# A change to a kernel

A Trainium2 kernel in Tile for eight cores. Each change is traced through the code before it is run; then its result is given, and at the end why.

## The reference

~~~python
import jax, jax.numpy as jnp
from jax import lax
import numpy as np
D_MODEL = 1024
BATCH = 1
SEQ = 512
DEPTH = 2
CHUNK = 64
D_MIX = D_MODEL
D_CONV = D_MIX // 2
D_POOL = D_MIX - D_CONV
CONV_HEADS = 8
CONV_WIDTH = 31
POOL_WINDOWS = (2, 4, 8, 16)
N_POOL_GROUPS = len(POOL_WINDOWS)
POOL_GROUP = D_POOL // N_POOL_GROUPS
D_IN = 2 * D_CONV + D_POOL
PEER_HEADS = 8
N_KEYS = 128
N_EXPERTS = N_KEYS * N_KEYS
D_KEY = 256
D_HALF = D_KEY // 2
PEER_TOPK = 16
PEER_BLOCK = 128
EPS = 1e-6
kernel_name = "hybrid_conv_pool_peer_encoder"
def rmsnorm(x, g):
    xf = x.astype(jnp.float32)
    y = xf * lax.rsqrt(jnp.mean(xf * xf, axis=-1, keepdims=True) + EPS)
    return (y * g.astype(jnp.float32)).astype(x.dtype)
def modulate(h, shift, scale):
    return h * (1 + scale[:, None, :]) + shift[:, None, :]
def conv_mixer(z_val, z_gate, w_dw, b_dw, ln_g, ln_b):
    u = z_val * jax.nn.sigmoid(z_gate)
    y = lax.conv_general_dilated(
        u, w_dw[:, None, :], window_strides=(1,),
        padding=[(CONV_WIDTH - 1, 0)],
        dimension_numbers=("NWC", "WIO", "NWC"),
        feature_group_count=D_CONV) + b_dw
    yf = y.astype(jnp.float32)
    mu = jnp.mean(yf, axis=-1, keepdims=True)
    var = jnp.mean(jnp.square(yf - mu), axis=-1, keepdims=True)
    yn = (yf - mu) * lax.rsqrt(var + EPS) * ln_g.astype(jnp.float32) + ln_b.astype(jnp.float32)
    return jax.nn.silu(yn).astype(z_val.dtype)
def pool_mixer(z, w_grp, b_grp, scale):
    B, S, _ = z.shape
    zf = z.astype(jnp.float32)
    cs = jnp.cumsum(zf, axis=1)
    t1 = jnp.arange(1, S + 1, dtype=jnp.float32)[None, :, None]
    outs = []
    for g, w in enumerate(POOL_WINDOWS):
        sl = slice(g * POOL_GROUP, (g + 1) * POOL_GROUP)
        csg = cs[:, :, sl]
        lagged = jnp.pad(csg, ((0, 0), (w, 0), (0, 0)))[:, :S]
        cnt = jnp.minimum(t1, float(w))
        outs.append((csg - lagged) / cnt - zf[:, :, sl])
    p = jnp.concatenate(outs, axis=-1).astype(z.dtype).reshape(B, S, N_POOL_GROUPS, POOL_GROUP)
    y = jnp.einsum("bsgc,gcd->bsgd", p, w_grp) + b_grp
    return y.reshape(B, S, D_POOL) * scale
def peer(h, w_q, sub_keys, u_tab, v_tab):
    B, S, D = h.shape
    T = B * S
    hf = h.reshape(T, D)
    q = (hf @ w_q).reshape(T, PEER_HEADS, 2, D_HALF)
    s = jnp.einsum("thpd,hpkd->thpk", q, sub_keys).astype(jnp.float32)
    top_v, top_i = lax.top_k(s, PEER_TOPK)
    comb = (top_v[:, :, 0, :, None] + top_v[:, :, 1, None, :]).reshape(
        T, PEER_HEADS, PEER_TOPK * PEER_TOPK)
    best_v, best_j = lax.top_k(comb, PEER_TOPK)
    i1 = jnp.take_along_axis(top_i[:, :, 0], best_j // PEER_TOPK, axis=-1)
    i2 = jnp.take_along_axis(top_i[:, :, 1], best_j % PEER_TOPK, axis=-1)
    idx = (i1 * N_KEYS + i2).astype(jnp.int32)
    gate = jax.nn.softmax(best_v, axis=-1).astype(h.dtype)
    M = PEER_HEADS * PEER_TOPK
    nb = T // PEER_BLOCK
    xs = hf.reshape(nb, PEER_BLOCK, D)
    ids = idx.reshape(nb, PEER_BLOCK, M)
    gs = gate.reshape(nb, PEER_BLOCK, M)
    def block(args):
        xb, ib, gb = args
        a = jnp.einsum("tmd,td->tm", u_tab[ib], xb)
        wgt = gb * jax.nn.gelu(a, approximate=False)
        return jnp.einsum("tm,tmd->td", wgt, v_tab[ib])
    y = lax.map(block, (xs, ids, gs))
    return y.reshape(B, S, D)
def setup_float32(seed: int = 0) -> dict:
    key = jax.random.key(0)
    ks = jax.random.split(key, 24)
    f32 = jnp.float32
    D = D_MODEL
    def nrm(k, shape, scale):
        return jax.random.normal(k, shape, f32) * scale
    return {
        "x": nrm(ks[0], (BATCH, SEQ, D), 1.0),
        "c": nrm(ks[1], (BATCH, D), 1.0),
        "w_ada": nrm(ks[2], (DEPTH, D, 6 * D), 0.5 * D ** -0.5),
        "b_ada": nrm(ks[3], (DEPTH, 6 * D), 0.02),
        "norm1_g": 1.0 + nrm(ks[4], (DEPTH, D), 0.05),
        "norm2_g": 1.0 + nrm(ks[5], (DEPTH, D), 0.05),
        "w_in": nrm(ks[6], (DEPTH, D, D_IN), D ** -0.5),
        "w_out": nrm(ks[7], (DEPTH, D_MIX, D), D_MIX ** -0.5),
        "conv_w": nrm(ks[8], (DEPTH, CONV_WIDTH, D_CONV), CONV_WIDTH ** -0.5),
        "conv_b": nrm(ks[9], (DEPTH, D_CONV), 0.02),
        "conv_ln_g": 1.0 + nrm(ks[10], (DEPTH, D_CONV), 0.05),
        "conv_ln_b": nrm(ks[11], (DEPTH, D_CONV), 0.02),
        "pool_w": nrm(ks[12], (DEPTH, N_POOL_GROUPS, POOL_GROUP, POOL_GROUP), POOL_GROUP ** -0.5),
        "pool_b": nrm(ks[13], (DEPTH, N_POOL_GROUPS, POOL_GROUP), 0.02),
        "pool_scale": 1.0 + nrm(ks[14], (DEPTH, D_POOL), 0.1),
        "peer_wq": nrm(ks[15], (DEPTH, D, PEER_HEADS * D_KEY), D ** -0.5),
        "peer_keys": nrm(ks[16], (DEPTH, PEER_HEADS, 2, N_KEYS, D_HALF), D_HALF ** -0.5),
        "peer_u": nrm(ks[17], (DEPTH, N_EXPERTS, D), D ** -0.5),
        "peer_v": nrm(ks[18], (DEPTH, N_EXPERTS, D), (PEER_HEADS * PEER_TOPK) ** -0.5),
        "final_g": 1.0 + nrm(ks[19], (D,), 0.05),
    }
def reference_float32(x, c, w_ada, b_ada, norm1_g, norm2_g, w_in, w_out, conv_w, conv_b,
              conv_ln_g, conv_ln_b, pool_w, pool_b, pool_scale, peer_wq, peer_keys,
              peer_u, peer_v, final_g):
    cond = jax.nn.silu(c)
    for l in range(DEPTH):
        mod = cond @ w_ada[l] + b_ada[l]
        sh1, sc1, g1, sh2, sc2, g2 = jnp.split(mod, 6, axis=-1)
        h = modulate(rmsnorm(x, norm1_g[l]), sh1, sc1)
        z = h @ w_in[l]
        ya = conv_mixer(z[..., :D_CONV], z[..., D_CONV:2 * D_CONV],
                        conv_w[l], conv_b[l], conv_ln_g[l], conv_ln_b[l])
        yb = pool_mixer(z[..., 2 * D_CONV:], pool_w[l], pool_b[l], pool_scale[l])
        mix = jnp.concatenate([ya, yb], axis=-1) @ w_out[l]
        x = x + g1[:, None, :] * mix
        h = modulate(rmsnorm(x, norm2_g[l]), sh2, sc2)
        x = x + g2[:, None, :] * peer(h, peer_wq[l], peer_keys[l], peer_u[l], peer_v[l])
    return rmsnorm(x, final_g)
_drawn_inputs = setup_float32
def setup_float32(seed=0):
    import zlib
    import numpy as np
    out = dict(_drawn_inputs(seed))
    spreads = {}
    factors = {'norm1_g': 3.355,
     'norm2_g': 8.0,
     'conv_b': 8.0,
     'conv_ln_g': 5.498,
     'conv_ln_b': 8.0,
     'pool_b': 8.0,
     'peer_wq': 2.858,
     'peer_keys': 2.828,
     'peer_u': 3.158,
     'peer_v': 2.842}
    for name, (base, spread) in spreads.items():
        noise = np.random.default_rng([zlib.crc32(name.encode()), seed]).standard_normal(out[name].shape)
        drawn = base * np.exp(spread * noise) if base else spread * noise
        out[name] = __import__('jax').numpy.asarray(drawn.astype(out[name].dtype))
    for name, factor in factors.items():
        out[name] = (out[name] * factor).astype(out[name].dtype)
    return out
def setup_inputs():
    return {k: jnp.asarray(v).astype(jnp.bfloat16) for k, v in setup_float32(0).items()}
def reference(**inputs):
    out = reference_float32(**{k: v.astype(jnp.float32) for k, v in inputs.items()})
    return jax.tree.map(lambda v: v.astype(jnp.bfloat16), out)
~~~

## The kernel

This version passes the check below. Parts that the changes do not touch are left out, as marked.

~~~python
from contextlib import contextmanager
import numpy as np
import concourse.bass as bass
from concourse import mybir
from concourse.kernels.custom_comms.mesh import tile_mesh_allgather_device, tile_mesh_alltoall_device
AF = mybir.ActivationFunctionType
ALU = mybir.AluOpType
AX = mybir.AxisListType
F32 = mybir.dt.float32
BF = mybir.dt.bfloat16
F16 = mybir.dt.float16
U32 = mybir.dt.uint32
I32 = mybir.dt.int32
GROUPS = [list(range(8))]
EPS = 1e-6
LAG = 2
CORES = ("core_a", "core_b", "hbm")
def input_shard_spec():
    return {
        "w_ada": (None, None, CORES),
        "b_ada": (None, CORES),
        "conv_w": (None, None, CORES),
# ... lines 23 to 29 left out
def _core_table():
    t = np.zeros((8, 128, 24), np.float32)
    for r in range(8):
        g = r // 2
        w = 2 << g
        t[r, :, 0:4] = [1.0, float(g >= 1), float(g >= 2), float(g >= 3)]
        t[r, :, 4] = 1.0 / w
        t[r, :, 8:24] = 1.0 / np.minimum(np.arange(16) + 1.0, float(w))
    return t.reshape(8 * 128, 24)
def kernel(tc, ins, outs):
    nc = tc.nc
    P = nc.gpsimd
    out = outs[0]
    with tc.sbuf_pool(name="sb", bufs=1) as sb, tc.psum_pool(name="ps", bufs=1) as ps:
        def st(shape, dt, name, tag=None, bufs=None):
            kw = {}
            if tag is not None:
                kw["tag"] = tag
            if bufs is not None:
                kw["bufs"] = bufs
            return sb.tile(shape, dt, name=name, **kw)
        def pt(shape, dt, name, tag, bufs):
            return ps.tile(shape, dt, name=name, tag=tag, bufs=bufs)
        def gather(o, i, pat="R p f -> S p R f"):
            tile_mesh_allgather_device(tc, o, i, pat, replica_groups=GROUPS)
        def a2a(o, i):
            tile_mesh_alltoall_device(tc, o, i, replica_groups=GROUPS)
        def after(a, b):
            info = mybir.DependencyInfo(mybir.DependencyClass.NoSync, mybir.DependencyReason.DATA)
            tc.add_manual_dep(a.ins, b.ins.name, info, reason="order")
        class Ordered:
            def __init__(self):
                self.prev = None
            def _next(self, i):
                if self.prev is not None:
                    after(i, self.prev)
                self.prev = i
                return i
            def matmul(self, *a, **k):
                return self._next(nc.tensor.matmul(*a, **k))
            def transpose(self, *a, **k):
                return self._next(nc.tensor.transpose(*a, **k))
        T = Ordered()
        class Gated:
            def __init__(self, eng):
                self.eng = eng
                self.behind = []
            def __getattr__(self, name):
                f = getattr(self.eng, name)
                def call(*a, **k):
                    i = f(*a, **k)
                    for b in self.behind:
                        after(i, b)
                    return i
                return call
        V, S = Gated(nc.vector), Gated(nc.scalar)
        @contextmanager
        def gate(v, s=None):
            V.behind.append(v)
            if s is not None:
                S.behind.append(s)
            yield
            V.behind.pop()
            if s is not None:
                S.behind.pop()
        def hold(ap):
            w = nc.sync.dma_start(out=seen[0:1, 127:128], in_=ap.bitcast(BF))
            after(w, loads_i[-1])
            loads_i.append(w)
        loads = []
        seen = st([1, 128], BF, "seen")
        def load(dst, src):
            i = nc.sync.dma_start(out=dst, in_=src)
            if loads_i:
                after(i, loads_i[-1])
            if len(loads) >= LAG:
                info = mybir.DependencyInfo(mybir.DependencyClass.Sync, mybir.DependencyReason.DATA)
                tc.add_manual_dep(i.ins, loads[-LAG].ins.name, info, reason="pace")
            loads_i.append(i)
            loads.append(i)
        loads_i = []
        table = nc.inline_tensor(_core_table())
# ... lines 112 to 123 left out
        def load_wada(l):
            wada[l] = []
            n = 2 if l == 0 else 4
            for h in range(n):
                k = 8 // n
                w = st([128, k, 768], BF, f"wada{l}{h}", tag="aw" if l == 0 else "u", bufs=3)
                load(w[:], ins["w_ada"][l, 128 * k * h:128 * k * (h + 1), :].rearrange("(k p) n -> p k n", p=128))
                wada[l] += [w[:, i] for i in range(k)]
# ... lines 132 to 141 left out
        def load_small():
            nc.sync.dma_start(out=coret[:], in_=table[bass.ds(pid * 128, 128), :])
            for h in range(2):
                nc.sync.dma_start(out=rows[R_LG:R_LG + 16, 64 * h:64 * h + 64], in_=ins["conv_ln_g"].rearrange("l (b p) -> (l b) p", p=64))
                nc.sync.dma_start(out=rows[R_LB:R_LB + 16, 64 * h:64 * h + 64], in_=ins["conv_ln_b"].rearrange("l (b p) -> (l b) p", p=64))
            nc.sync.dma_start(out=rows[R_CB:R_CB + 2, 0:64], in_=ins["conv_b"][:, :])
            nc.sync.dma_start(out=rows[R_PB:R_PB + 2, 0:64], in_=ins["pool_b"].rearrange("l g p -> l (g p)"))
            nc.sync.dma_start(out=rows[R_PS:R_PS + 2, 0:64], in_=ins["pool_scale"][:, :])
            nc.sync.dma_start(out=rows[R_N2:R_N2 + 16, :], in_=ins["norm2_g"].rearrange("l (b p) -> (l b) p", p=128))
            nc.sync.dma_start(out=rows[R_FG:R_FG + 8, :], in_=ins["final_g"].rearrange("(b p) -> b p", p=128))
            for h in range(2):
                nc.sync.dma_start(out=cws[1][0:31, 64 * h:64 * h + 64], in_=ins["conv_w"][1])
# ... lines 154 to 173 left out
        P.iota(iotak[:], pattern=[[1, 16], [0, 16]], base=0, channel_multiplier=0, allow_small_or_imprecise_dtypes=True)
        xps = pt([128, 1024], BF, "xps", "pT", 1)
        for b in range(8):
            T.transpose(xps[:, 64 * b:64 * b + 64], xin[:, 128 * b:128 * b + 128], idb[0:64, 0:64])
        xv = xps[:, 0:512].rearrange("p (b t) -> p b t", t=64)
        xs = {}
        for c in range(2):
            xs[0, c] = st([128, 8, 32], F32, f"xT{c}", tag="x", bufs=4)
            V.tensor_copy(out=xs[0, c][:], in_=xv[:, :, 32 * c:32 * c + 32])
        vps = pt([128, 512], BF, "vps", "pG", 1)
        T.transpose(vps[:, 0:64], rowa[:], idb[0:64, 0:64])
        veca = st([128, 64], F32, "veca")
        V.tensor_copy(out=veca[:], in_=vps[:, 0:64])
        vec = st([128, 128], F32, "vec")
        def late_vecs():
            vp2 = pt([128, 512], BF, "vp2", "pG", 1)
            T.transpose(vp2[:, 0:128], rows[:], idb[:])
            V.tensor_copy(out=vec[:], in_=vp2[:, 0:128])
# ... lines 192 to 201 left out
        def make_mod(l):
            mp = pt([128, 512], F32, f"mp{l}", "pX", 2)
            for k in range(8):
                for cb in range(6):
# ... lines 206 to 214 left out
            mg = st([128, 8, 6], F32, f"mg{l}")
            made[l] = m6
            yield
            gather(mg[:], m6[:])
            mods[l] = m = st([128, 48], F32, f"mod{l}")
            src = mg[:].rearrange("p a b -> p (a b)")
            V.scalar_tensor_tensor(out=m[:, 8:16], in0=src[:, 8:16], scalar=1.0, in1=veca[:, R_N1 + 8 * l:R_N1 + 8 * l + 8], op0=ALU.add, op1=ALU.mult)
            V.tensor_copy(out=m[:, 0:8], in_=src[:, 0:8])
            yield src
        def finish_mod(l, src):
            m = mods[l]
            V.tensor_copy(out=m[:, 24:32], in_=src[:, 24:32])
            V.tensor_copy(out=m[:, 40:48], in_=src[:, 40:48])
            V.scalar_tensor_tensor(out=m[:, 32:40], in0=src[:, 32:40], scalar=1.0, in1=vec[:, R_N2 + 8 * l:R_N2 + 8 * l + 8], op0=ALU.add, op1=ALU.mult)
            V.tensor_scalar(out=m[:, 16:24], in0=src[:, 16:24], scalar1=0.5, scalar2=None, op0=ALU.mult)
        taps = {}
        def mix_taps(l):
            cps = pt([128, 1024], BF, f"cps{l}", "pT", 1)
            T.transpose(cps[:, 0:32], cws[l][:], idb[0:32, 0:32])
            cwt = st([128, 32], BF, f"cwt{l}", tag="cwt", bufs=2)
            V.tensor_scalar(out=cwt[:], in0=cps[:, 0:32], scalar1=0.5, scalar2=None, op0=ALU.mult)
            dg = st([128, 32, 64], BF, f"dg{l}", tag="dg", bufs=1)
            P.tensor_tensor(out=dg[:], in0=id2[:].unsqueeze(1).broadcast_to([128, 32, 64]), in1=cwt[:].unsqueeze(2).broadcast_to([128, 32, 64]), op=ALU.mult)
            taps[l] = dg
        def load_mix(l):
            w = {}
            w["wi"] = st([128, 8, 256], BF, f"wi{l}", tag="wi", bufs=1)
            src = ins["w_in"][l]
            load(w["wi"][:, :, 0:64], src[:, bass.ds(pid * 64, 64)].rearrange("(k p) n -> p k n", p=128))
            load(w["wi"][:, :, 64:128], src[:, bass.ds(pid * 64 + 512, 64)].rearrange("(k p) n -> p k n", p=128))
            load(w["wi"][:, :, 128:256], src[:, bass.ds((pid // 2) * 128 + 1024, 128)].rearrange("(k p) n -> p k n", p=128))
            w["pw"] = st([128, 64], BF, f"pw{l}", tag="pw", bufs=2)
            nc.sync.dma_start(out=w["pw"][:], in_=ins["pool_w"][l, 0])
            w["dg"] = taps[l]
            return w
        def load_wo(l):
            ts = []
            for q in range(2):
                w = st([128, 4, 1024], BF, f"wo{l}{q}", tag="aw", bufs=3)
                for h in range(2):
                    load(w[64 * h:64 * h + 64], ins["w_out"][l, 512 * h + 256 * q:512 * h + 256 * q + 256, :].rearrange("(r p) n -> p r n", p=64))
                ts.append(w)
            return ts
        def load_wq(l, j):
            w = st([128, 8, 512], BF, f"wq{l}{j}", tag="wv", bufs=4)
            for h in range(2):
                load(w[:, 4 * h:4 * h + 4], ins["peer_wq"][l, 512 * h:512 * h + 512, 512 * j:512 * j + 512].rearrange("(k p) n -> p k n", p=128))
            return w
        def load_v(l, j):
            w = st([128, 16, 256], BF, f"v{l}{j}", tag="wv", bufs=4)
            for h in range(2):
                load(w[:, 8 * h:8 * h + 8], ins["peer_v"][l, 1024 * h:1024 * h + 1024, 256 * j:256 * j + 256].rearrange("(e p) d -> p e d", p=128))
            return w
        uts = {0: [], 1: []}
        us = {0: [], 1: []}
        def load_u(l, j):
            w = st([128, 2, 1024], BF, f"u{l}{j}", tag="u", bufs=3)
            us[l].append(w)
            load(w[:], ins["peer_u"][l, 256 * j:256 * j + 256, :].rearrange("(q p) d -> p q d", p=128))
        def flip_u(l, n):
            for k in range(n):
                e = len(uts[l])
                w = us[l][e // 2]
                tp = pt([128, 1024], BF, f"tp{l}{e}", "pT" if e % 2 == 0 else "pG", 1)
                for b in range(8):
                    T.transpose(tp[:, 128 * b:128 * b + 128], w[:, e % 2, 128 * b:128 * b + 128], idb[:])
                uT = st([128, 8, 128], BF, f"uT{l}{e}", tag="uT", bufs=16)
                eng = V.tensor_copy if l == 1 and e % 3 == 2 else S.copy
                eng(out=uT[:].rearrange("p a b -> p (a b)"), in_=tp[:])
                uts[l].append(uT)
        nwarm = 0
        def warm(n):
            nonlocal nwarm
            nwarm += 1
            d = pt([128, 512], F32, f"warm{nwarm}", "pX", 2)
            for k in range(n):
                T.matmul(d[:], lhsT=idh[:], rhs=iotae[:, 0:32, :], start=True, stop=True)
        def load_keys(l):
            kn = st([128, 16, 128], BF, f"kn{l}", tag="s8", bufs=1)
            load(kn[:], ins["peer_keys"][l].rearrange("h p k d -> k (h p) d"))
            return kn
        def flip_keys(l, kn):
            kt = st([128, 16, 128], BF, f"kt{l}", tag="kt", bufs=1)
            for h in range(2):
                kp = pt([128, 1024], BF, f"kp{l}{h}", "pT" if h == 0 else "pG", 1)
                for j in range(8):
                    T.transpose(kp[:, 128 * j:128 * j + 128], kn[:, 8 * h + j, :], idb[:])
                S.copy(out=kt[:, 8 * h:8 * h + 8, :].rearrange("p a b -> p (a b)"), in_=kp[:])
            kts[l] = kt
        def rsqrt(v, name):
            n, w = v.shape[0], v.shape[1]
            def f(nm, dt=F32):
                return st([n, w], dt, f"{nm}{name}", tag=nm, bufs=1)
            ih, y, vh, t1 = f("rs_i", I32), f("rs_y"), f("rs_h"), f("rs_t")
            V.tensor_scalar(out=ih[:], in0=v.bitcast(I32), scalar1=1, scalar2=None, op0=ALU.logical_shift_right)
            V.tensor_scalar(out=y[:].bitcast(I32), in0=ih[:], scalar1=-1.0, scalar2=float(0x5F376908), op0=ALU.mult, op1=ALU.add)
            V.tensor_scalar(out=vh[:], in0=v, scalar1=-0.5, scalar2=None, op0=ALU.mult)
            for k in (1.50087896, 1.50000057):
                V.tensor_tensor(out=t1[:], in0=y[:], in1=y[:], op=ALU.mult)
                V.tensor_tensor(out=t1[:], in0=t1[:], in1=vh[:], op=ALU.mult)
                V.scalar_tensor_tensor(out=y[:], in0=t1[:], scalar=k, in1=y[:], op0=ALU.add, op1=ALU.mult)
            return y
        def bw(ap, w):
            return ap.unsqueeze(2).broadcast_to([ap.shape[0], ap.shape[1], w])
        def mean_sq(x, name):
            rp = pt([128, 512], F32, f"rp{name}", "pM", 1)
            T.matmul(rp[:, 0:32], lhsT=epsr[:], rhs=one1[:, 0:32], start=True, stop=False)
            sq = st([128, 8, 32], F32, f"sq{name}", tag="m", bufs=10)
            S.activation(sq[:], x, AF.Square)
            rd = st([128, 32], F32, f"rd{name}", tag="rd", bufs=2)
            last["rd"] = V.tensor_reduce(out=rd[:], in_=sq[:].rearrange("p b t -> p t b"), axis=AX.X, op=ALU.add)
            last[name + "r"] = T.matmul(rp[:, 0:32], lhsT=ones[:], rhs=rd[:], start=False, stop=True)
            return rp[:, 0:32]
        def norm_mod(x, a, b, name, rp, send):
            xa = st([128, 8, 32], F32, f"xa{name}", tag="m", bufs=10)
            after(V.tensor_tensor(out=xa[:], in0=x, in1=bw(a, 32), op=ALU.mult), last["rd"])
            r = rsqrt(rp, name)
            t = st([128, 8, 32], F32, f"t{name}", tag="m", bufs=10)
            V.tensor_tensor(out=t[:], in0=xa[:], in1=r[:].unsqueeze(1).broadcast_to([128, 8, 32]), op=ALU.mult)
            pair = st([128, 8, 2, 32], F16, f"pair{name}", tag="pair", bufs=2)
            if send is not None:
                hi = st([128, 8, 32], F16, f"hi{name}", tag="hi", bufs=2)
                V.tensor_tensor(out=hi[:], in0=t[:], in1=bw(b, 32), op=ALU.add)
                send(hi)
                S.copy(out=pair[:, :, 0, :], in_=hi[:])
                V.tensor_tensor(out=t[:], in0=t[:], in1=bw(b, 32), op=ALU.add)
                last["pair"] = V.tensor_tensor(out=pair[:, :, 1, :], in0=t[:], in1=hi[:], op=ALU.subtract)
            else:
                V.tensor_tensor(out=t[:], in0=t[:], in1=bw(b, 32), op=ALU.add)
                V.tensor_copy(out=pair[:, :, 0, :], in_=t[:])
                V.tensor_tensor(out=pair[:, :, 1, :], in0=t[:], in1=pair[:, :, 0, :], op=ALU.subtract)
            return pair
        hgs, yrs, pairs, sps, gts, kts = {}, {}, {}, {}, {}, {}
        def head(l, c, rp=None):
            m = mods[l]
            if rp is None:
                rp = mean_sq(xs[l, c][:], f"a{l}{c}")
            pair = norm_mod(xs[l, c][:], m[:, 8:16], m[:, 0:8], f"a{l}{c}", rp, None)
            hgs[l, c] = hg = st([128, 8, 512], F16, f"hg{l}{c}", tag="r8", bufs=2)
            gather(hg[:], pair[:].rearrange("p a i t -> p (a i t)"))
        def heads(l, rps):
            m = mods[l]
            ps2 = [norm_mod(xs[l, c][:], m[:, 8:16], m[:, 0:8], f"a{l}{c}", rps[c], None) for c in range(2)]
            for c in range(2):
                hgs[l, c] = st([128, 8, 512], F16, f"hg{l}{c}", tag="r8", bufs=2)
            with tc.collective(replica_groups=GROUPS, shared_outs=[hgs[l, 0][:], hgs[l, 1][:]], sems=2) as cc:
                for c in range(2):
                    inc = cc.remote_dma_broadcast_einops(hgs[l, c][:], ps2[c][:].rearrange("p a i t -> p (a i t)"), remote_sem=cc.sems[c], repeat="R p f -> S p R f")
                    cc.wait_inc(cc.sems[c], inc, acquire=[hgs[l, c][:]])
        def zproj(l, c, w, tag):
            hg = hgs[l, c]
            zs = []
            for nm, c0 in (("zc", 0), ("zq", 128)):
                z = pt([128, 512], F32, f"{nm}{l}{c}", tag, 2)
                for i in range(2):
                    for b in range(8):
                        j = T.matmul(z[:, 0:256], lhsT=w["wi"][:, b, c0:c0 + 128], rhs=hg[:, :, 64 * b + 32 * i:64 * b + 32 * i + 32], start=(i == 0 and b == 0), stop=(i == 1 and b == 7))
                zs.append(z[:, 0:256])
            last["z"] = j
            return zs
        hist = {}
        def mix_a(l, c, w, zs):
            zc, zq = zs
            zp = st([128, 272], F32, f"zp{l}{c}", tag="zp", bufs=2)
            up = st([128, 288], F16, f"up{l}{c}", tag="up", bufs=2)
            V.memset(up[:, 286:288], 0.0)
            if c == 0:
                V.memset(zp[:, 0:16], 0.0)
                V.memset(up[:, 0:30], 0.0)
            else:
                hz, hu = hist[l]
                V.tensor_copy(out=zp[:, 0:16], in_=hz[:, 256:272])
# ... lines 387 to 395 left out
            yield
            cv = pt([128, 512], F32, f"cv{l}{c}", "pX", 2)
            for k in range(0, 32, 2):
                last["cv"] = T.matmul(cv[:, 0:257], lhsT=w["dg"][:, k:k + 2, :], rhs=up[:, k:k + 257], start=(k == 0), stop=(k == 30))
# ... lines 400 to 416 left out
            yield
            pp = pt([128, 512], F32, f"pp{l}{c}", "pX", 2)
            for i in range(2):
                last["pp"] = T.matmul(pp[0:64, 0:256], lhsT=w["pw"][:], rhs=ph[:, i], start=(i == 0), stop=(i == 1))
# ... lines 421 to 439 left out
        def mix_b(l, c, wo):
            m = mods[l]
            yr = yrs[l, c]
            yv = yr[:, :, 0, :]
            yf = st([128, 8, 32], F32, f"yf{l}{c}", tag="m", bufs=10)
            def half_mean(src, nm):
                rd = st([128, 16], F32, f"{nm}r{l}{c}", tag="rd2", bufs=2)
                V.tensor_reduce(out=rd[:], in_=src.rearrange("p r t -> p t r"), axis=AX.X, op=ALU.add)
                o = pt([128, 512], F32, f"{nm}{l}{c}", "pM", 1)
                if nm == "va":
                    T.matmul(o[:, 0:16], lhsT=epsr[:], rhs=one1[:, 0:16], start=True, stop=False)
                last["stat"] = T.matmul(o[:, 0:16], lhsT=ones5[:], rhs=rd[:], start=(nm != "va"), stop=True)
                return o[:, 0:16]
            def bt(ap):
                return ap.unsqueeze(1).broadcast_to([128, 8, 16])
            mu = half_mean(yv, "mu")
            yc = st([128, 8, 16], F32, f"yc{l}{c}", tag="m", bufs=10)
            V.tensor_tensor(out=yc[:], in0=yv, in1=bt(mu), op=ALU.subtract)
            sq = st([128, 8, 16], F32, f"ysq{l}{c}", tag="m", bufs=10)
            S.activation(sq[:], yc[:], AF.Square)
            yield
            va = half_mean(sq[:], "va")
            V.tensor_tensor(out=yc[:], in0=yc[:], in1=bw(vec[:, R_LG + 8 * l:R_LG + 8 * l + 8], 16), op=ALU.mult)
            for h in range(2):
                S.copy(out=yf[64:128, :, 16 * h:16 * h + 16], in_=yr[64 * h:64 * h + 64, :, 1, :])
            r = rsqrt(va, f"l{l}{c}")
            V.tensor_tensor(out=yc[:], in0=yc[:], in1=bt(r[:]), op=ALU.mult)
            V.tensor_tensor(out=yc[:], in0=yc[:], in1=bw(vec[:, R_LB + 8 * l:R_LB + 8 * l + 8], 16), op=ALU.add)
            th2 = st([128, 8, 16], F32, f"th2{l}{c}", tag="m", bufs=10)
            S.activation(th2[:], yc[:], AF.Tanh, scale=0.5)
            for h in range(2):
                V.scalar_tensor_tensor(out=yf[0:64, :, 16 * h:16 * h + 16], in0=th2[64 * h:64 * h + 64], scalar=1.0, in1=yc[64 * h:64 * h + 64], op0=ALU.add, op1=ALU.mult)
            yy = st([128, 8, 2, 32], F16, f"yy{l}{c}", tag="pair", bufs=2)
            V.tensor_copy(out=yy[:, :, 0, :], in_=yf[:])
            last["yy"] = V.tensor_tensor(out=yy[:, :, 1, :], in0=yf[:], in1=yy[:, :, 0, :], op=ALU.subtract)
            yield
            mx = pt([128, 512], F32, f"mx{l}{c}", "pX", 2)
            for b in range(8):
                for q in range(8):
                    last["wo"] = T.matmul(mx[:, 64 * b:64 * b + 64], lhsT=wo[q // 4][:, q % 4, 128 * b:128 * b + 128], rhs=yy[:, q], start=(b == 0 and q == 0), stop=(b == 7 and q == 7))
            x1 = st([128, 8, 32], F32, f"x1{l}{c}", tag="x", bufs=4)
            V.tensor_reduce(out=x1[:], in_=mx[:].rearrange("p (b i t) -> p b t i", i=2, t=32), axis=AX.X, op=ALU.add)
            V.tensor_tensor(out=x1[:], in0=x1[:], in1=bw(m[:, 16:24], 32), op=ALU.mult)
            V.tensor_tensor(out=x1[:], in0=x1[:], in1=xs[l, c][:], op=ALU.add)
            xm[l, c] = x1
            yield
        xm = {}
        h2 = {}
        def norm2(l, c):
            m = mods[l]
            rp = mean_sq(xm[l, c][:], f"b{l}{c}")
            h2[l, c] = hg = st([128, 8, 256], F16, f"h2g{l}{c}", tag="r4", bufs=3)
            pairs[l, c] = norm_mod(xm[l, c][:], m[:, 32:40], m[:, 24:32], f"b{l}{c}", rp, lambda hi: gather(hg[:], hi[:].rearrange("p a t -> p (a t)")))
        def query(l, c, wq):
            pair = pairs[l, c]
            kt = kts[l]
            qs = []
            for g in range(2):
                qp = pt([128, 512], F32, f"qp{l}{c}{g}", "pX", 2)
                for j in range(8):
                    k = 8 * g + j
                    for b in range(8):
                        T.matmul(qp[:, 64 * j:64 * j + 64], lhsT=wq[k // 4][:, b, 128 * (k % 4):128 * (k % 4) + 128], rhs=pair[:, b], start=(b == 0), stop=(b == 7))
                qf = st([128, 8, 32], F32, f"qf{l}{c}{g}", tag="m", bufs=10)
                V.tensor_reduce(out=qf[:], in_=qp[:].rearrange("p (j i t) -> p j t i", i=2, t=32), axis=AX.X, op=ALU.add)
                qh = st([128, 8, 32], F16, f"qh{l}{c}{g}", tag="q", bufs=4)
                S.copy(out=qh[:], in_=qf[:])
                ql = st([128, 8, 32], F16, f"ql{l}{c}{g}", tag="q", bufs=4)
                V.tensor_tensor(out=ql[:], in0=qf[:], in1=qh[:], op=ALU.subtract)
                qs.append((qh, ql))
            yield
            sp = pt([128, 4, 128], F32, f"sp{l}{c}", "pS", 1)
            for h in range(8):
                hq, hh = h % 4, h // 4
                for p in range(2):
                    hp = 2 * h + p
                    for i in range(2):
                        last["sp"] = T.matmul(sp[32 * hq:32 * hq + 32, 2 * hh + p, :], lhsT=qs[hp // 8][i][:, hp % 8, :], rhs=kt[:, hp, :], start=(i == 0), stop=(i == 1), tile_position=(0, 32 * hq))
            sps[l, c] = sp
            yield
        pqhs = {}
        def select(l, c):
            sp = sps[l, c]
            tv = st([128, 4, 16], F32, f"tv{l}{c}", tag="tv", bufs=2)
            ti = st([128, 4, 16], U32, f"ti{l}{c}", tag="ti", bufs=2)
            for r in range(4):
                s2 = st([128, 128], F32, f"s2{l}{c}{r}", tag="s2", bufs=2)
                V.max(out=tv[:, r, 0:8], in_=sp[:, r, :])
                V.max_index(out=ti[:, r, 0:8], in_max=tv[:, r, 0:8], in_values=sp[:, r, :])
                V.match_replace(out=s2[:], in_to_replace=tv[:, r, 0:8], in_values=sp[:, r, :], imm_value=-3.0e38)
                V.max(out=tv[:, r, 8:16], in_=s2[:])
                V.max_index(out=ti[:, r, 8:16], in_max=tv[:, r, 8:16], in_values=s2[:])
            tif = st([128, 4, 16], F16, f"tif{l}{c}", tag="tif", bufs=2)
            V.tensor_copy(out=tif[:], in_=ti[:])
            yield
            comb = []
            for h2 in range(2):
                cb = st([128, 16, 16], F32, f"cb{l}{c}{h2}", tag="m", bufs=10)
                V.tensor_tensor(out=cb[:], in0=tv[:, 2 * h2, :].unsqueeze(2).broadcast_to([128, 16, 16]), in1=tv[:, 2 * h2 + 1, :].unsqueeze(1).broadcast_to([128, 16, 16]), op=ALU.add)
                comb.append(cb)
            bv = st([128, 2, 16], F32, f"bv{l}{c}", tag="bv", bufs=2)
            bj = st([128, 2, 16], U32, f"bj{l}{c}", tag="bj", bufs=2)
            for h2 in range(2):
                cf = comb[h2][:].rearrange("q a b -> q (a b)")
                c2 = st([128, 256], F32, f"c2{l}{c}{h2}", tag="c2", bufs=1)
                V.max(out=bv[:, h2, 0:8], in_=cf)
                V.max_index(out=bj[:, h2, 0:8], in_max=bv[:, h2, 0:8], in_values=cf)
                V.match_replace(out=c2[:], in_to_replace=bv[:, h2, 0:8], in_values=cf, imm_value=-3.0e38)
                V.max(out=bv[:, h2, 8:16], in_=c2[:])
                V.max_index(out=bj[:, h2, 8:16], in_max=bv[:, h2, 8:16], in_values=c2[:])
            sm = st([128, 2, 16], F32, f"sm{l}{c}", tag="sm", bufs=2)
            V.tensor_tensor(out=sm[:], in0=bv[:], in1=bv[:, :, 0:1].broadcast_to([128, 2, 16]), op=ALU.subtract)
            S.activation(sm[:], sm[:], AF.Exp)
            yield
            ab = st([128, 2, 2, 16], U32, f"ab{l}{c}", tag="ab", bufs=2)
            V.tensor_scalar(out=ab[:, 0], in0=bj[:], scalar1=4, scalar2=None, op0=ALU.logical_shift_right)
            V.tensor_scalar(out=ab[:, 1], in0=bj[:], scalar1=15, scalar2=None, op0=ALU.bitwise_and)
            abf = st([128, 2, 2, 16], F16, f"abf{l}{c}", tag="abf", bufs=2)
            V.tensor_copy(out=abf[:], in_=ab[:])
            pk = st([128, 3, 2, 16], F32, f"pk{l}{c}", tag="pk", bufs=2)
            for p in range(2):
                e1 = st([128, 2, 16, 16], F16, f"e1{l}{c}{p}", tag="e1", bufs=1)
                for h2 in range(2):
                    V.tensor_tensor(out=e1[:, h2], in0=abf[:, p, h2].unsqueeze(1).broadcast_to([128, 16, 16]), in1=iotak[:], op=ALU.is_equal)
                    V.tensor_tensor(out=e1[:, h2], in0=e1[:, h2], in1=tif[:, 2 * h2 + p, :].unsqueeze(2).broadcast_to([128, 16, 16]), op=ALU.mult)
                    V.tensor_reduce(out=pk[:, p, h2, :], in_=e1[:, h2].rearrange("q a k -> q k a"), axis=AX.X, op=ALU.add)
            ss = st([128, 2], F32, f"ss{l}{c}", tag="ss", bufs=2)
            V.tensor_reduce(out=ss[:], in_=sm[:], axis=AX.X, op=ALU.add)
            V.reciprocal(out=ss[:], in_=ss[:])
            V.tensor_tensor(out=pk[:, 2], in0=sm[:], in1=ss[:].unsqueeze(2).broadcast_to([128, 2, 16]), op=ALU.mult)
            pq = st([128, 3, 32], F32, f"pq{l}{c}", tag="pq", bufs=2)
            V.transpose(pq[:].rearrange("q a b -> q (a b)"), pk[:].rearrange("q a b c -> q (a b c)"))
            pqh = st([128, 3, 32], F16, f"pqh{l}{c}", tag="pqh", bufs=2)
            V.tensor_copy(out=pqh[:], in_=pq[:])
            pqhs[l, c] = pqh
            yield
        def build(l, c, pqh, behind=None):
            gs = st([128, 8, 512], F16, f"gs{l}{c}", tag="s8", bufs=1)
            gv = gs[:].rearrange("p r (i t) -> p (r i) t", t=32)
            ohs = []
            for h in range(2):
                def pb(j):
                    return pqh[:, j, 16 * h:16 * h + 16].unsqueeze(1).broadcast_to([128, 128, 16])
                oh1 = st([128, 128, 16], F16, f"oh1{l}{c}{h}", tag="oh", bufs=3)
                i = V.tensor_tensor(out=oh1[:], in0=iotae[:], in1=pb(0), op=ALU.is_equal)
                if behind is not None and h == 0:
                    after(i, behind)
                V.tensor_tensor(out=oh1[:], in0=oh1[:], in1=pb(2), op=ALU.mult)
                oh2 = st([128, 128, 16], F16, f"oh2{l}{c}{h}", tag="oh", bufs=3)
                V.tensor_tensor(out=oh2[:], in0=iotae[:], in1=pb(1), op=ALU.is_equal)
                for q in range(4):
                    if q % 2 == 0 and h + q > 0:
                        yield
                    gp = pt([128, 4, 128], F32, f"gp{l}{c}{h}{q}", "pG" if q % 2 == 0 else "pT", 1)
                    for t in range(4):
                        T.matmul(gp[:, t, :], lhsT=oh2[:, :, 4 * q + t], rhs=oh1[:, :, 4 * q + t], start=True, stop=True)
                    t0 = 16 * h + 4 * q
                    S.copy(out=gv[:, :, t0:t0 + 4].rearrange("p i t -> p t i"), in_=gp[:])
            g = st([128, 8, 16, 32], F16, f"gr{l}{c}", tag="r8", bufs=2)
            a2a(g[:].rearrange("p r i t -> p r (i t)"), gs[:])
            gts[l, c] = g
            yield
        aw = {}
        def a_tiles(l, c, ps_):
            if (l, c) not in aw:
                aw[l, c] = st([128, 16, 256], F16, f"aw{l}{c}", tag="aw", bufs=3)
            for k in ps_:
                ap = pt([128, 512], F32, f"ap{l}{c}{k}", "pA", 2)
                for i in range(2):
                    for b in range(8):
                        j = T.matmul(ap[:, 256 * i:256 * i + 256], lhsT=uts[l][2 * k + i][:, b, :], rhs=h2[l, c][:, :, 32 * b:32 * b + 32], start=(b == 0), stop=(b == 7))
                S.activation(aw[l, c][:, 2 * k:2 * k + 2].rearrange("p e f -> p (e f)"), ap[:], AF.Gelu)
            return j
        def weigh(l, c):
            g = gts[l, c]
            for k in range(4):
                v = aw[l, c][:, 4 * k:4 * k + 4].rearrange("p e (r t) -> p e r t", t=32)
                i = V.tensor_tensor(out=v, in0=v, in1=g[:, :, 4 * k:4 * k + 4, :].rearrange("p r e t -> p e r t"), op=ALU.mult)
            last["weigh"] = i
        ysd, yrv = {}, {}
        def values(l, c, vt, js, beside=()):
            if (l, c) not in ysd:
                ysd[l, c] = st([128, 2, 8, 128], F16, f"ysd{l}{c}", tag="ysd", bufs=1)
            for j in js:
                yp = pt([128, 512], F32, f"yp{l}{c}{j}", "pA", 2)
                for i in range(2):
                    for e in range(16):
                        T.matmul(yp[:, 256 * i:256 * i + 256], lhsT=vt[j][:, e, 128 * i:128 * i + 128], rhs=aw[l, c][:, e], start=(e == 0), stop=(e == 15))
                    if beside:
                        w = beside.pop(0)
                        if w is not None:
                            next(w)
                S.copy(out=ysd[l, c][:, j // 2, :, 64 * (j % 2):64 * (j % 2) + 64].rearrange("p r (b t) -> p b r t", t=32), in_=yp[:].rearrange("p (b r t) -> p b r t", r=8, t=32))
                if j % 2 == 1:
                    if (l, c) not in yrv:
                        yrv[l, c] = st([128, 2, 8, 128], F16, f"yrv{l}{c}", tag="r4", bufs=3)
                    a2a(yrv[l, c][:, j // 2], ysd[l, c][:, j // 2])
        def settle(l, c, h):
            m = mods[l]
            if h == 0:
                xs[l + 1, c] = st([128, 8, 32], F32, f"x2{l}{c}", tag="x", bufs=4)
            yt = pt([128, 512], F32, f"yt{l}{c}{h}", "pS" if h == 0 else "pM", 1)
            for r in range(8):
                i = T.matmul(yt[:, 0:128], lhsT=idh[:], rhs=yrv[l, c][:, h, r, :], start=(r == 0), stop=(r == 7))
            xc = xs[l + 1, c][:, 4 * h:4 * h + 4, :]
            V.tensor_tensor(out=xc, in0=yt[:, 0:128].rearrange("p (a b) -> p a b", b=32), in1=bw(m[:, 40 + 4 * h:44 + 4 * h], 32), op=ALU.mult)
            V.tensor_tensor(out=xc, in0=xc, in1=xm[l, c][:, 4 * h:4 * h + 4, :], op=ALU.add)
            return i
        def emit(c):
            x = xs[2, c][:]
            rp = mean_sq(x, f"f{c}")
            xa = st([128, 8, 32], F32, f"xf{c}", tag="m", bufs=10)
            V.tensor_tensor(out=xa[:], in0=x, in1=bw(vec[:, R_FG:R_FG + 8], 32), op=ALU.mult)
            r = rsqrt(rp, f"f{c}")
            ob = st([128, 8, 32], BF, f"ob{c}", tag="hi", bufs=2)
            V.tensor_tensor(out=ob[:], in0=xa[:], in1=r[:].unsqueeze(1).broadcast_to([128, 8, 32]), op=ALU.mult)
            op = pt([128, 1024], BF, f"op{c}", "pT", 1)
            for b in range(8):
                g, j = b // 2, b % 2
                T.transpose(op[32 * g:32 * g + 32, 128 * j:128 * j + 128], ob[:, b, :], idb[:], tile_position=(0, 32 * g))
            ot = st([128, 256], BF, f"ot{c}", tag="hi", bufs=2)
            V.tensor_copy(out=ot[:], in_=op[:, 0:256])
            og = st([128, 8, 256], BF, f"og{c}", tag="r4", bufs=3)
            gather(og[:], ot[:])
            for g in range(4):
                dst = out[0].rearrange("(c r t) n -> c t r n", c=2, t=32)[c, :, :, 256 * g:256 * g + 256]
                (nc.sync if g % 2 == 0 else nc.scalar).dma_start(out=dst, in_=og[32 * g:32 * g + 32])
        m0 = make_mod(0)
        next(m0)
        next(m0)
        mg0 = next(m0)
        rp = [mean_sq(xs[0, c][:], f"a0{c}") for c in range(2)]
        mix_taps(0)
        mw = load_mix(0)
        load_small()
        P.iota(iotae[:], pattern=[[1, 128], [0, 16]], base=0, channel_multiplier=0, allow_small_or_imprecise_dtypes=True)
        for j in range(3):
            load_u(0, j)
        with tc.high_priority():
            heads(0, rp)
        hold(hgs[0, 1][0:1, 0, 0:1])
        wo = load_wo(0)
        kn = load_keys(0)
        wq = [load_wq(0, j) for j in range(4)]
        late_vecs()
        finish_mod(0, mg0)
        flip_u(0, 2)
        warm(6)
        zs = {}
        zs[0] = zproj(0, 0, mw, "pA")
        with tc.high_priority():
            a0 = mix_a(0, 0, mw, zs[0])
            next(a0)
            next(a0)
        flip_u(0, 2)
        with tc.high_priority():
            next(a0)
        zs[1] = zproj(0, 1, mw, "pA")
        a1 = mix_a(0, 1, mw, zs[1])
        next(a1)
        b0, b1 = (mix_b(0, c, wo) for c in range(2))
        with tc.high_priority():
            next(b0)
            next(b0)
        with gate(last["yy"]):
            next(a1)
        for j in range(3, 8):
            load_u(0, j)
        with tc.high_priority():
            next(b0)
            warm(4)
            norm2(0, 0)
        next(a1)
        with gate(last["pair"]):
            flip_keys(0, kn)
            flip_u(0, 2)
            next(b1)
            next(b1)
        q = query(0, 0, wq)
        next(q)
        next(b1)
        next(q)
        s0 = select(0, 0)
        next(s0)
        flip_u(0, 2)
        mix_taps(1)
        flip_u(0, 2)
        a_tiles(0, 0, range(1))
        flip_u(0, 2)
        norm2(0, 1)
        next(s0)
        next(s0)
        p0 = pqhs[0, 0]
        a_tiles(0, 0, range(1, 2))
        flip_u(0, 2)
        a_tiles(0, 0, range(2, 4))
        flip_u(0, 2)
        load_wada(1)
        a_tiles(0, 0, range(4, 7))
        m1 = make_mod(1)
        next(m1)
        a_tiles(0, 0, range(7, 8))
        g0 = build(0, 0, p0)
        next(g0)
        q = query(0, 1, wq)
        next(q)
        vt = [load_v(0, j) for j in range(4)]
        for j in range(3):
            load_u(1, j)
        next(g0)
        next(q)
        a_tiles(0, 1, range(0, 1))
        next(g0)
        a_tiles(0, 1, range(1, 2))
        next(g0)
        next(m1)
        with tc.high_priority():
            weigh(0, 0)
        mg1 = next(m1)
        s1 = select(0, 1)
        for k in range(3):
            next(s1)
        p1 = pqhs[0, 1]
        a_tiles(0, 1, range(2, 6))
        finish_mod(1, mg1)
        mw = load_mix(1)
        g1 = build(0, 1, p1, last["weigh"])
        values(0, 0, vt, range(4), [None, g1, g1, g1, g1])
        a_tiles(0, 1, range(6, 7))
        with tc.high_priority():
            settle(0, 0, 0)
        a_tiles(0, 1, range(7, 8))
        with tc.high_priority():
            settle(0, 0, 1)
            rp = mean_sq(xs[1, 0][:], "a10")
            head(1, 0, rp)
        weigh(0, 1)
        wo = load_wo(1)
        kn = load_keys(1)
        values(0, 1, vt, range(0, 1))
        wq = [load_wq(1, 0)]
        flip_u(1, 2)
        load_u(1, 3)
        zs[0] = zproj(1, 0, mw, "pX")
        with tc.high_priority():
            a0 = mix_a(1, 0, mw, zs[0])
            next(a0)
        values(0, 1, vt, range(1, 2))
        wq.append(load_wq(1, 1))
        with tc.high_priority():
            next(a0)
            flip_u(1, 2)
            next(a0)
        load_u(1, 4)
        values(0, 1, vt, range(2, 3))
        wq.append(load_wq(1, 2))
        b0 = mix_b(1, 0, wo)
        with tc.high_priority():
            next(b0)
            next(b0)
        flip_keys(1, kn)
        flip_u(1, 2)
        load_u(1, 5)
        values(0, 1, vt, range(3, 4))
        wq.append(load_wq(1, 3))
        flip_u(1, 2)
        load_u(1, 6)
        load_u(1, 7)
        with tc.high_priority():
            next(b0)
        settle(0, 1, 0)
        with tc.high_priority():
            norm2(1, 0)
            settle(0, 1, 1)
            rp = mean_sq(xs[1, 1][:], "a11")
        flip_u(1, 6)
        head(1, 1, rp)
        q = query(1, 0, wq)
        next(q)
        flip_u(1, 2)
        next(q)
        s0 = select(1, 0)
        next(s0)
        zs[1] = zproj(1, 1, mw, "pX")
        a1 = mix_a(1, 1, mw, zs[1])
        next(a1)
        with gate(last["gl"], last["th"]):
            next(s0)
        a_tiles(1, 0, range(0, 1))
        next(a1)
        with gate(last["ph"]):
            next(s0)
        p0 = pqhs[1, 0]
        a_tiles(1, 0, range(1, 2))
        next(a1)
        b1 = mix_b(1, 1, wo)
        a_tiles(1, 0, range(2, 4))
        next(b1)
        next(b1)
        with gate(last["yy"]):
            g0 = build(1, 0, p0)
        a_tiles(1, 0, range(4, 7))
        next(b1)
        a_tiles(1, 0, range(7, 8))
        norm2(1, 1)
        q = query(1, 1, wq)
        next(q)
        with gate(last["pair"]):
            next(g0)
        next(q)
        a_tiles(1, 1, range(1))
        next(g0)
        a_tiles(1, 1, range(1, 2))
        next(g0)
        a_tiles(1, 1, range(2, 3))
        next(g0)
        vt = [load_v(1, j) for j in range(4)]
        with tc.high_priority():
            weigh(1, 0)
        s1 = select(1, 1)
        for k in range(3):
            next(s1)
        p1 = pqhs[1, 1]
        a_tiles(1, 1, range(3, 8))
        g1 = build(1, 1, p1, last["weigh"])
        values(1, 0, vt, range(4), [g1, g1, g1, g1])
        weigh(1, 1)
        settle(1, 0, 0)
        values(1, 1, vt, range(1))
        settle(1, 0, 1)
        emit(0)
        values(1, 1, vt, range(1, 4))
        settle(1, 1, 0)
        settle(1, 1, 1)
        emit(1)
~~~

## The check

Each version is built for the chip and then run in the instruction-level simulator with its race detector on. The run must end, and the outputs must be finite and agree with the reference within bounds. A version can fail by a data race, a semaphore race, a deadlock, NaN or inf, wrong values, a read of memory that it has not written, or a refusal by the build. The simulator fills memory that was never written with NaN and refuses most reads of bytes that still belong to an earlier tile. Tile gives a tile its slot at its first write; tiles of one tag take their slots in the order in which the code first writes them, while other ready work may be reordered; a deadlock over slots is found when the kernel is built. The race detector takes semaphore waits and drains, with what follows from them, as order. Queue order serves between TensorE's matmuls and transposes, except in the row-tile case below; on another engine it does not order a compute instruction's write after an earlier compute instruction's read, whatever the distance. It also counts as data races, when nothing orders them, two engines on one PSUM bank and 32-partition quadrant, reads included; two matmuls from different row tiles of one tiling mode into one bank and quadrant; and two Pool instructions in which different Q7 cores both read or both write the same 16 partitions, the cores being counted from each operand's start partition. A wait on an engine's compute instruction covers its earlier compute instructions. Most reads of SBUF or PSUM bytes last written under another tensor's name are refused, padding included.

## Change 1, to the kernel above

~~~diff
--- before.py
+++ after.py
@@ -233,6 +233,10 @@
             T.transpose(cps[:, 0:32], cws[l][:], idb[0:32, 0:32])
             cwt = st([128, 32], BF, f"cwt{l}", tag="cwt", bufs=2)
             V.tensor_scalar(out=cwt[:], in0=cps[:, 0:32], scalar1=0.5, scalar2=None, op0=ALU.mult)
+            cwts[l] = cwt
+        cwts = {}
+        def mix_band(l):
+            cwt = cwts[l]
             dg = st([128, 32, 64], BF, f"dg{l}", tag="dg", bufs=1)
             P.tensor_tensor(out=dg[:], in0=id2[:].unsqueeze(1).broadcast_to([128, 32, 64]), in1=cwt[:].unsqueeze(2).broadcast_to([128, 32, 64]), op=ALU.mult)
             taps[l] = dg
@@ -316,8 +320,8 @@
             return y
         def bw(ap, w):
             return ap.unsqueeze(2).broadcast_to([ap.shape[0], ap.shape[1], w])
-        def mean_sq(x, name):
-            rp = pt([128, 512], F32, f"rp{name}", "pM", 1)
+        def mean_sq(x, name, tag="pM"):
+            rp = pt([128, 512], F32, f"rp{name}", tag, 1)
             T.matmul(rp[:, 0:32], lhsT=epsr[:], rhs=one1[:, 0:32], start=True, stop=False)
             sq = st([128, 8, 32], F32, f"sq{name}", tag="m", bufs=10)
             S.activation(sq[:], x, AF.Square)
@@ -627,8 +631,8 @@
                         T.matmul(yp[:, 256 * i:256 * i + 256], lhsT=vt[j][:, e, 128 * i:128 * i + 128], rhs=aw[l, c][:, e], start=(e == 0), stop=(e == 15))
                     if beside:
                         w = beside.pop(0)
-                        if w is not None:
-                            next(w)
+                        for f in w:
+                            f() if callable(f) else next(f)
                 S.copy(out=ysd[l, c][:, j // 2, :, 64 * (j % 2):64 * (j % 2) + 64].rearrange("p r (b t) -> p b r t", t=32), in_=yp[:].rearrange("p (b r t) -> p b r t", r=8, t=32))
                 if j % 2 == 1:
                     if (l, c) not in yrv:
@@ -670,6 +674,8 @@
         mg0 = next(m0)
         rp = [mean_sq(xs[0, c][:], f"a0{c}") for c in range(2)]
         mix_taps(0)
+        mix_taps(1)
+        mix_band(0)
         mw = load_mix(0)
         load_small()
         P.iota(iotae[:], pattern=[[1, 128], [0, 16]], base=0, channel_multiplier=0, allow_small_or_imprecise_dtypes=True)
@@ -684,7 +690,7 @@
         late_vecs()
         finish_mod(0, mg0)
         flip_u(0, 2)
-        warm(6)
+        warm(9)
         zs = {}
         zs[0] = zproj(0, 0, mw, "pA")
         with tc.high_priority():
@@ -705,11 +711,12 @@
             next(a1)
         for j in range(3, 8):
             load_u(0, j)
+        warm(4)
         with tc.high_priority():
             next(b0)
-            warm(4)
+        next(a1)
+        with tc.high_priority():
             norm2(0, 0)
-        next(a1)
         with gate(last["pair"]):
             flip_keys(0, kn)
             flip_u(0, 2)
@@ -721,12 +728,11 @@
         next(q)
         s0 = select(0, 0)
         next(s0)
-        flip_u(0, 2)
-        mix_taps(1)
-        flip_u(0, 2)
+        flip_u(0, 4)
         a_tiles(0, 0, range(1))
         flip_u(0, 2)
         norm2(0, 1)
+        mix_band(1)
         next(s0)
         next(s0)
         p0 = pqhs[0, 0]
@@ -764,60 +770,56 @@
         finish_mod(1, mg1)
         mw = load_mix(1)
         g1 = build(0, 1, p1, last["weigh"])
-        values(0, 0, vt, range(4), [None, g1, g1, g1, g1])
-        a_tiles(0, 1, range(6, 7))
+        values(0, 0, vt, range(4), [[], [g1], [g1], [g1], [g1]])
+        a_tiles(0, 1, range(6, 8))
         with tc.high_priority():
             settle(0, 0, 0)
-        a_tiles(0, 1, range(7, 8))
-        with tc.high_priority():
-            settle(0, 0, 1)
-            rp = mean_sq(xs[1, 0][:], "a10")
-            head(1, 0, rp)
         weigh(0, 1)
         wo = load_wo(1)
         kn = load_keys(1)
-        values(0, 1, vt, range(0, 1))
-        wq = [load_wq(1, 0)]
-        flip_u(1, 2)
         load_u(1, 3)
-        zs[0] = zproj(1, 0, mw, "pX")
-        with tc.high_priority():
-            a0 = mix_a(1, 0, mw, zs[0])
-            next(a0)
-        values(0, 1, vt, range(1, 2))
-        wq.append(load_wq(1, 1))
-        with tc.high_priority():
-            next(a0)
-            flip_u(1, 2)
-            next(a0)
         load_u(1, 4)
-        values(0, 1, vt, range(2, 3))
-        wq.append(load_wq(1, 2))
+        wq = []
+        def own(f, *a):
+            def g():
+                with tc.high_priority():
+                    f(*a)
+            return g
+        def flips(n):
+            return lambda: flip_u(1, n)
         b0 = mix_b(1, 0, wo)
-        with tc.high_priority():
-            next(b0)
-            next(b0)
+        rps = {}
+        def z10():
+            zs[0] = zproj(1, 0, mw, "pX")
+            mx[0] = mix_a(1, 0, mw, zs[0])
+            next(mx[0])
+        def stat(c):
+            rps[c] = mean_sq(xs[1, c][:], f"a1{c}", "pM" if c == 0 else "pS")
+        mx = {}
+        values(0, 1, vt, range(4), [
+            [own(settle, 0, 0, 1), flips(1)],
+            [own(stat, 0), own(lambda: head(1, 0, rps[0])), lambda: wq.append(load_wq(1, 0)), flips(1)],
+            [flips(1)],
+            [flips(1), lambda: wq.append(load_wq(1, 1)), lambda: load_u(1, 5), own(z10)],
+            [own(lambda: next(mx[0])), flips(1)],
+            [own(lambda: next(mx[0])), flips(1), lambda: wq.append(load_wq(1, 2)), lambda: load_u(1, 6)],
+            [own(next, b0), flips(1)],
+            [lambda: wq.append(load_wq(1, 3)), lambda: load_u(1, 7), own(settle, 0, 1, 0), own(next, b0)],
+        ])
         flip_keys(1, kn)
         flip_u(1, 2)
-        load_u(1, 5)
-        values(0, 1, vt, range(3, 4))
-        wq.append(load_wq(1, 3))
+        with tc.high_priority():
+            settle(0, 1, 1)
+            stat(1)
+            next(b0)
+            norm2(1, 0)
+        head(1, 1, rps[1])
         flip_u(1, 2)
-        load_u(1, 6)
-        load_u(1, 7)
-        with tc.high_priority():
-            next(b0)
-        settle(0, 1, 0)
-        with tc.high_priority():
-            norm2(1, 0)
-            settle(0, 1, 1)
-            rp = mean_sq(xs[1, 1][:], "a11")
-        flip_u(1, 6)
-        head(1, 1, rp)
         q = query(1, 0, wq)
         next(q)
         flip_u(1, 2)
         next(q)
+        flip_u(1, 3)
         s0 = select(1, 0)
         next(s0)
         zs[1] = zproj(1, 1, mw, "pX")
@@ -862,7 +864,7 @@
         p1 = pqhs[1, 1]
         a_tiles(1, 1, range(3, 8))
         g1 = build(1, 1, p1, last["weigh"])
-        values(1, 0, vt, range(4), [g1, g1, g1, g1])
+        values(1, 0, vt, range(4), [[g1], [g1], [g1], [g1]])
         weigh(1, 1)
         settle(1, 0, 0)
         values(1, 1, vt, range(1))
~~~

### Trace

1. The hunks, in order.
- `mix_taps` is split: it keeps `cps` (tag "pT") and `cwt` (tag "cwt", bufs 2); the new `mix_band` writes `dg` (tag "dg", bufs 1) and sets `taps[l]`.
- `mean_sq` takes a PSUM tag.
- `values`: each `beside` entry is now a list of callables or generators.
- Prologue: `mix_taps(1)` moves up before `load_mix(0)` and `load_small()`; `mix_band(0)` follows. It touches `cws[1]`.
- `warm(6)` becomes `warm(9)`, tag "pX".
- `warm(4)` moves before `next(b0)`, and `next(a1)` moves before `norm2(0, 0)`.
- Two `flip_u(0, 2)` merge into `flip_u(0, 4)`; `mix_band(1)` goes after `norm2(0, 1)`.
- Layer boundary: `values(0, 1, ...)` becomes one call with eight entries; tags "u" (3), "uT" (16), "wv" (4), "pS", "pM", "pX", "pA", "r8", "r4".
- Last hunk: list syntax for `g1`.

2. Who writes `cws[1]` before its first read? The reader is in `mix_taps`: `T.transpose(cps[:, 0:32], cws[l][:], idb[0:32, 0:32])`. The printed writer is the last loop of `load_small`: `nc.sync.dma_start(out=cws[1][0:31, 64 * h:64 * h + 64], in_=ins["conv_w"][1])`, h = 0 and 1, which covers partitions 0 to 30 and columns 0 to 127. The transpose reads 32 partitions by 128 columns, as the `idb[0:32, 0:32]` operand and the 32 output columns show. Before the change the order was `load_small()` and, much later, `mix_taps(1)`. The new order is `mix_taps(0)`, `mix_taps(1)`, `mix_band(0)`, `load_mix(0)`, `load_small()`. Tile derives dependencies from the order in which accesses are traced. The transpose is now traced first, so it gets no wait on the two DMAs; the DMAs instead wait for the transpose, as a write after a read. The transpose therefore reads `cws[1]` before the conv weights of layer 1 arrive, on every schedule.

3. What do those bytes hold then? The allocation of `cws` and any other writer lie in left-out lines (112 to 123, 132 to 141, 154 to 173). The DMA covers 31 of 32 rows, so in the passing version row 31 has another writer, which is not printed. On the printed lines, rows 0 to 30 have no writer before the read, which makes it a read of never-written SBUF. If an unseen clear covers the whole tile before this point, the read is legal, `cwt1` is zero, and layer 1's convolution is reduced to its bias, which gives finite wrong values. Neither case computes the reference.

4. Tags "cwt" and "pT" in the prologue. `cwt0` and `cwt1` take the two slots. `cps1` needs the single "pT" slot, which `cps0` gives up after the `V.tensor_scalar` that reads it; that instruction needs nothing later. The name `cwts` is bound before the first call. The Pool `tensor_tensor` reads SBUF only and keeps its operands.

5. Tag "dg". `dg1` needs the slot of `dg0`, whose last readers are the `cv` matmuls of `mix_a(0, 1)`, issued at `with gate(last["yy"]): next(a1)`, well before `mix_band(1)`. `load_mix(1)` reads `taps[1]` after `mix_band(1)` has set it. This closes on that call order.

6. Tag "pX" in layer 0. `warm` tiles have only TensorE writers with `start=True, stop=True`. The new order is `cv01`, `warm2`, `mx00`, `pp01`. `mx00` can take the slot of `warm2`, free after four matmuls; the readers of `cv01` are in left-out lines 421 to 439, traced in the `next(a1)` that follows. `pp01` takes the slot of `cv01` or `mx00`, whichever is freed first; the readers of neither need `pp01`. No printed line closes a cycle here.

7. Flip and load counts. Layer 0: 2, 2, 2, 4, 2, 2, 2 gives 16. At `flip_u(0, 4)`, e runs 6 to 9 and needs `us[0][3]` and `us[0][4]`, both loaded by `range(3, 8)`. Layer 1: entries 0 to 6 flip e = 0 to 6, then 2, 2, 2, 3 gives 16, all before `a_tiles(1, 0, ...)`. Flip e = 6 uses `us[1][3]`; e = 15 uses `us[1][7]`, loaded in entry 7. The "uT" slots of layer 0 are last read by `a_tiles(0, 1, range(6, 8))`, now ahead of every layer 1 flip.

8. Can the chain of `load` calls deadlock? Each load follows the previous one. `load_u(1, 3)` needs the slot of `u10`, freed after flips e = 0 and 1 (entries 0 and 1); `load_u(1, 4)` needs `u11`, freed after e = 3 (entry 3). Behind them sit `wq10` to `wq13`, first used in `query(1, 0)`, after all these flips. `wi1` is loaded earlier by `load_mix(1)`, so `z10` does not depend on them. `load_wq(1, 0)` in entry 1 takes the slot of `v00`, whose last matmul (j = 0, i = 1) is traced just before the entry; entries 3, 5 and 7 match j = 1, 2 and 3. `u15` needs `u12` (e = 5, entry 5), `u16` needs `u13` (e = 7), and `u17` needs `u14` (e = 9). Flip e = 8 needs `u14`, loaded after e = 3. `wq13` sits behind `u16`, so after e = 7, which precedes the query. `kn1` ("s8") follows `gs01`, which its all-to-all frees. The chain has no cycle.

9. PSUM inside `values(0, 1)`. `z10` uses "pX", so the two "pA" slots stay with `yp`. `settle(0, 0, 1)` writes `yt` in "pM", and VectorE frees it before `stat(0)`. Entry 7 runs `settle(0, 1, 0)`, which reads `yrv[0, 1][:, 0]`, sent after j = 1; its `yt` is in "pS", free since `select(0, 1)`. Afterwards `settle(0, 1, 1)` takes "pM", `stat(1)` takes "pS", and `norm2(1, 0)` takes "pM". Both tags hold one 2 KiB bank, so the PSUM total is unchanged. `sp10` needs "pS" after `rsqrt` in `head(1, 1, rps[1])` has read it, and `head` needs no later matmul. The separate tag is what keeps `norm2` from blocking on `rps[1]`.

10. Generator steps. `mx[0]` gets three `next` calls, `b0` gets three, and `g1` gets four in each layer, as before. `mix_b`'s body first runs in entry 6, after the third `next(mx[0])` in entry 5; the write of `yrs[1, 0]` is in left-out lines. `hg10` ("r8") takes the slot of `gr00`, freed by `weigh(0, 0)`. `mix_b`'s own `mx` is a local name and does not clash.

11. Weighing. Steps 4 to 10 found no slot cycle, illegal operand or added space, so the build is expected to succeed. The fault of step 2 is certain on every schedule and comes in the prologue, ahead of the layer boundary work. On the printed lines the transpose in `mix_taps(1)` reads rows of `cws[1]` that nothing has written, so the forecast is a read of unwritten memory. NaN is the same fault seen later; finite wrong values are the alternative if the tile is cleared whole beforehand.

Verdict before the run: it reads memory that it has not written, or goes out of bounds (chance of passing: 3 in 100).

### Result

The version gave wrong values.

~~~text
AssertionError: relative error 7.820808e-01 > 2e-2
assert 0.7820808134433288 < 0.02
~~~

## Trying a fix

Steps 2 and 3 found it: `mix_taps(1)` precedes the `load_small()` that fills `cws[1]`. The 7.820808e-01 against 2e-2 is step 3's finite alternative, so the tile was likely cleared earlier. Moving the call behind `load_small()` supplies the order and keeps it early.

~~~diff
--- before.py
+++ after.py
@@ -675,8 +675,8 @@
         rp = [mean_sq(xs[0, c][:], f"a0{c}") for c in range(2)]
         mix_taps(0)
-        mix_taps(1)
         mix_band(0)
         mw = load_mix(0)
         load_small()
+        mix_taps(1)
         P.iota(iotae[:], pattern=[[1, 128], [0, 16]], base=0, channel_multiplier=0, allow_small_or_imprecise_dtypes=True)
         for j in range(3):
~~~

The transpose of `cws[1]` is now traced after both of its DMAs, so it waits for them, and `cwt1` holds the real taps. `cwt` still has two slots, and `cps1` frees "pT" before the first flip. The DMAs need nothing from TensorE, so no cycle arises. What remains is a second fault at the layer boundary that wrong values may have hidden; the slot counts there close. Chance of passing: 88 in 100.

The patched version passed the check.

The run confirms that the order of `mix_taps(1)` and `load_small()` was the fault, and that nothing else in the change fails the check; the patched version was not run on a chip. It cures the fault, giving up only the place ahead of the two loads. By the same rule, issuing the two `cws[1]` DMAs before `mix_taps(1)` would also serve (not run). The earlier clear stays a guess at left-out lines, marked as likely.

## Why change 1 failed

The deciding rule comes from the code's call order: Tile takes dependencies from trace order, so a load traced after its reader waits for that reader instead of feeding it. The original kernel was protected by calling `mix_taps(1)` after `load_small()`. A chip would be harmed too (not run): the program itself orders the weight load after its only printed reader.

The trace in hindsight. Step 2 found the cause; step 11 forecast the wrong kind of failure: "the forecast is a read of unwritten memory". It assumed that rows 0 to 30 had no earlier writer because none is printed.

Step 3 held the clue: "The DMA covers 31 of 32 rows, so in the passing version row 31 has another writer". The `cv` loop uses all 32 taps (`range(0, 32, 2)`, `k:k + 2`) while `CONV_WIDTH = 31`, so the last tap must contribute nothing. That suggests an early writer for row 31 but does not show one for rows 0 to 30; the finite result is what shows that those rows already held data. Step 3 named that branch and step 11 ranked it last. The clear itself is not printed.

The counts in steps 7, 8 and 10 hold on recount, and the patched version's pass shows no second fault. Step 9 is wrong in one detail: "pS" is not free since `select(0, 1)`, because `settle(0, 0, 0)` holds it afterwards with its own `yt`; VectorE reads that tile within the same call, so the conclusion stands.

To carry over. When a Tile change moves a reader earlier, check that every write it depends on, here a load, is still traced before it. If the load covers only part of what the reader takes in a passing kernel, another writer likely exists, and the early read may return finite filler instead of being refused.
